# A change to a kernel

A Trainium2 kernel in raw Bass. Each change is traced through the code before it is run; then its result is given, and at the end why.

## The inputs

From the reference program:

~~~python
D_MODEL = 1024
BATCH = 1
SEQ = 512
DEPTH = 2
HEAD_DIM = 64
N_ATTN_HEADS = 8
ATTN_WIDTH = N_ATTN_HEADS * HEAD_DIM
DILATED_PATTERNS = ((128, 1), (512, 4), (2048, 16))
ROPE_THETA = 10000.0
NEG_INF = -1e30
N_DELTA_HEADS = 4
DELTA_DK = 128
DELTA_DV = 128
DELTA_K_WIDTH = N_DELTA_HEADS * DELTA_DK
DELTA_V_WIDTH = N_DELTA_HEADS * DELTA_DV
DELTA_CONV = 4
DELTA_CHUNK = 64
MIX_WIDTH = ATTN_WIDTH + DELTA_V_WIDTH
IN_COLS = 3 * ATTN_WIDTH + 2 * DELTA_K_WIDTH + 2 * DELTA_V_WIDTH + 2 * N_DELTA_HEADS
D_FF = 2816
FFN_CONV = 3
EPS = 1e-6
CHUNK = 64
POOL_WIDTH = D_MODEL // 2
POOL_WINDOWS = (2, 4, 8, 16)
N_POOL_GROUPS = len(POOL_WINDOWS)
POOL_GROUP = POOL_WIDTH // N_POOL_GROUPS
ATTN_WIDTH_2 = D_MODEL - POOL_WIDTH
N_HEADS = ATTN_WIDTH_2 // HEAD_DIM
ROPE_DIM = HEAD_DIM // 4
ROPE_THETA_2 = 500000.0
IDX_HEADS = 8
IDX_DIM = 64
IDX_ROPE_DIM = IDX_DIM // 4
TOPK_MAX = 256
Q_BLOCK = 64
D_FF_2 = 4 * D_MODEL
IN_WIDTH = sum(SPLITS)
def setup_inputs(seed=0):
    out = dict(first_inputs(seed))
    for name, value in second_inputs(seed + 1).items():
        if name != "x":
            out[name + "_2"] = value
    return out
def setup_inputs(seed=0):
    import zlib
    import numpy as np
    out = dict(_drawn_inputs(seed))
    spreads = {}
    factors = {'ffn_conv_b': 3.306,
     'g_pre_mix_2': 3.429,
     'pool_scale_2': 4.934,
     'g_post_mix_2': 4.716,
     'g_pre_ffn_2': 4.478,
     'g_post_ffn_2': 5.022}
    for name, (base, spread) in spreads.items():
        noise = np.random.default_rng([zlib.crc32(name.encode()), seed]).standard_normal(out[name].shape)
        drawn = base * np.exp(spread * noise) if base else spread * noise
        out[name] = __import__('jax').numpy.asarray(drawn.astype(out[name].dtype))
    for name, factor in factors.items():
        out[name] = (out[name] * factor).astype(out[name].dtype)
    return out
~~~

## The kernel

This version passes the check below. Parts that the changes do not touch are left out, as marked.

~~~python
from contextlib import ExitStack
import math
import numpy as np
import concourse.bass as bass
from concourse import mybir
F32 = mybir.dt.float32
F32R = mybir.dt.float32r
I32 = mybir.dt.int32
ALU = mybir.AluOpType
ACT = mybir.ActivationFunctionType
AX_X = mybir.AxisListType.X
P = 128
S = 512
D = 1024
KD = D // P
NT = S // P
# ... lines 17 to 21 left out
HD = 64
HN = 4
CH = 64
# ... lines 25 to 31 left out
HCH = 16
# ... lines 33 to 38 left out
GROUPS = (28 + 16 + 2 * NJ + KD, 21 + 16 + NH2 + KD * FCHUNKS)
# ... lines 40 to 50 left out
SQ_OUT = ((16, 32), (8, 24))
# ... lines 52 to 56 left out
HALVES_IN = 18
def mixer_order():
# ... lines 59 to 76 left out
        out += [("scaled", 1, 0)] * (k == 15) + [("tile", 1, 0)] * (k == 16) + [("gated", 1, 0)] * (k == 18)
    done = 0
# ... lines 79 to 85 left out
    for m, step in enumerate(scans[1]):
# ... lines 87 to 89 left out
        done = upto
    out += fill(HALVES_IN + 6) + [("scaled", 3, 0)]
    done = HALVES_IN + 6
# ... lines 93 to 152 left out
    at, o = {}, 0
    for n, w in table:
        at[n] = (o, w)
# ... lines 156 to 160 left out
def constants():
# ... lines 162 to 166 left out
    inv = (1.0 / (np.float32(10000.0) ** (np.arange(0, HD, 2, dtype=np.float32) / np.float32(HD)))).astype(np.float32)
# ... lines 168 to 171 left out
    count = ((dist >= 0) & (dist <= 128)).astype(np.float64) + ((dist >= 0) & (dist % 4 == 0)) + ((dist >= 0) & (dist % 16 == 0))
    put("count", np.where(count > 0, np.log(np.maximum(count, 1)), NEG))
    for name, half, rot in (("turn1", 32, 64), ("turn2", 8, 16)):
# ... lines 175 to 206 left out
        self.sem = ctx.enter_context(nc.semaphore(name))
        self.per, self.credit = per, credit
    def at(self, w, k):
        return self.credit + (LAYERS * self.per[0] if w.b else 0) + w.L * self.per[w.b] + k
# ... lines 211 to 213 left out
def build(nc, d):
    ctx = ExitStack()
    with ctx:
        def sb(name, shape, dt, c=ctx):
            return c.enter_context(nc.sbuf_tensor(name, shape, dt))
        def signal(name, first, second, credit=0):
            return Signal(ctx, nc, name, (first, second), credit)
        par = sb("par", [P, PAR_W], F32)
        root = sb("root", [P, 2, 4 * NT], F32)
# ... lines 223 to 226 left out
        hH = sb("hH", [P, KD, S], F32R)
# ... lines 228 to 231 left out
        sq = sb("sq", [P, 2, S], F32)
# ... lines 233 to 268 left out
        with ExitStack() as share:
            mT2 = sb("mT2", [P, KD, S], F32, share)
# ... lines 271 to 278 left out
        with ExitStack() as share:
# ... lines 280 to 282 left out
            v2 = sb("v2", [P, NT, S], F32, share)
# ... lines 284 to 291 left out
            iw = sb("iw", [P, NT, 8], F32, share)
# ... lines 293 to 306 left out
        bank = [ctx.enter_context(nc.psum_tensor(f"bank{i}", [P, S], F32)) for i in range(8)]
        ACC = bank[0:2]
        STAT = bank[2]
        DB = bank[0:3]
# ... lines 311 to 316 stand in the diff
            pair = y // 2
            return ((PT, OA), (STAT, TRO))[pair % 2 if pair < 14 else 0][y % 2]
        SIDE = (bank[5], bank[6])
        def cst(name, a=0, b=None):
            o, n = CAT[name]
            return const[:, o + a:o + (n if b is None else b)]
        def prm(w, name, a, b):
            o = (PA2 if w.b else PA1)[name][0]
            return par[:, o + a:o + b]
# ... lines 326 to 331 left out
        acc_free = [signal(f"acc_free{b}", GROUPS[0] // 2, (GROUPS[1] + 1 - b) // 2, 1) for b in range(2)]
        piece_ready = signal("piece_ready", *PIECES)
        piece_hi = signal("piece_hi", *PIECES)
        piece_lo = signal("piece_lo", *PIECES, 2)
# ... lines 336 to 350 stand in the diff
        acc_scaled = signal("acc_scaled", 12 + 2 * NJ, 0)
        par_loaded = signal("par_loaded", 16, 16)
        par_in = signal("par_in", 1, 1)
        gates_in = signal("gates_in", 1, 1)
# ... lines 355 to 403 left out
        const_rest = ctx.enter_context(nc.semaphore("const_rest"))
        x_in = [ctx.enter_context(nc.semaphore(f"x_in{q}")) for q in range(4)]
        pos_in = ctx.enter_context(nc.semaphore("pos_in"))
        rope_sin_in = ctx.enter_context(nc.semaphore("rope_sin_in"))
# ... lines 408 to 413 stand in the diff
            return ap[:, 0:HN * CH].rearrange("p (h c) -> p h c", c=CH)
        def state_of(c):
            return sq[:, c % 3 - 1, :].rearrange("p (h c) -> p h c", c=P) if c % 3 else state[:, :, :]
        def out_stat(t, i):
# ... lines 418 to 434 left out
        MN, SUM, RS = 0, 4, 8
        PTS = ((pt1[:, 0, :], pt1[:, 1, :], *(r[:, :, :].rearrange("p h c -> p (h c)") for r in xtb)),
               (pt2[:, 0, :], pt2[:, 1, :], turn2[:, 0, :], turn2[:, 1, :]))
        def bias_of(b, i):
            if b == 0:
                return cst("count", S - P * (i + 1), S)
# ... lines 441 to 472 left out
        def pre_weight(w, half, k):
            return prm(w, "preff", k, k + 1) if half else par_next[:, k:k + 1]
# ... lines 475 to 493 left out
        def half_bank(b, h, second):
            return (ACC if b else SC)[half_at(b, h, second)[0]]
# ... lines 496 to 514 left out
        MT = (mT1, mT2)
        SQ_SUM = (rstd, sq_sum2)
        block = ctx.enter_context(nc.Block())
        @block.sync
        def _(sp):
            sp.dma_start(const[:, 0:CONST_FIRST], d["const"][:, 0:CONST_FIRST]).then_inc(const_in, 16)
            def load(w, src, i2, s):
# ... lines 522 to 524 left out
                sp.dma_start(dst, src).then_inc(loaded[s].sem, 16)
# ... lines 526 to 530 left out
            def halves(w, name, first_unit, p):
                second, j = divmod(p - HALF_OF[w.b][0], 4)
                src = d[name][bass.ds(first_unit + 2 * j, 2), :, 512 * second:512 * second + 512]
# ... lines 534 to 556 left out
            sp.wait_ge(x_ready.sem, x_ready.at(Where(1, LAYERS), 0))
# ... lines 558 to 563 left out
        def _(pool):
# ... lines 565 to 592 left out
            def piece_low(w, n, src, dst, hi, shape=lambda ap: ap):
                pool.wait_ge(piece_hi.sem, piece_hi.at(w, n + 1))
                pool.tensor_tensor(dst, shape(src), hi.bitcast(F32), ALU.subtract).then_inc(piece_lo.sem, 1)
# ... lines 596 to 606 left out
            def level(w, t, l):
                pool.tensor_tensor(eb[t % 2][:, :, 0:CH], ab[t % 2][:, :, 0:CH],
                                   over_heads(cst("level", l * CH, l * CH + CH)), ALU.mult).then_inc(lt_ready.sem, 1)
# ... lines 610 to 613 left out
            for q in range(4):
                pool.wait_ge(x_in[q], 16)
                pool.nop().then_inc(x_ready.sem, 2)
# ... lines 617 to 669 left out
            for L in range(LAYERS):
# ... lines 671 to 676 left out
                for u in range(IN2):
# ... lines 678 to 680 left out
                    if j is not None and j < N_ROT[1]:
                        bk, a = acc_of(w, u)
                        pool.wait_ge(acc_free[bk].sem, acc_free[bk].at(w, a + 1))
# ... lines 684 to 718 left out
        def _(act):
            for ring in (w_hi, unit_done, *acc_free, sq_used, sc_read, turn_done, ix_used):
                act.nop().then_inc(ring.sem, ring.credit)
            def w_high(w, i2, s):
                act.wait_ge(loaded[s].sem, loaded[s].at(w, 16 * (i2 + 1)))
                act.wait_ge(unit_done.sem, unit_done.at(w, 2 * i2 + s - 1))
                act.activation(wH[:, s, :], raw[:, s, :], ACT.Copy).then_inc(w_hi.sem, 1)
            def high_of(w, p):
                if w.b and p == WPOOL:
                    act.wait_ge(loaded[p % 2].sem, loaded[p % 2].at(w, 16 * (p // 2 + 1)))
                    act.activation(pwH[:, :], raw[:, p % 2, 0:S], ACT.Copy).then_inc(w_hi.sem, 1)
# ... lines 730 to 733 left out
            def second_high(w, half):
                p = FIRST[w.b][half] + 1
                act.wait_ge(loaded[1].sem, loaded[1].at(w, 16 * (p // 2 + 1)))
                act.activation(second_of(w, half)[0], raw[:, 1, :], ACT.Copy).then_inc(w_hi.sem, 1)
            def third_high(w, half):
# ... lines 739 to 741 left out
                act.activation(wH[:, 1, :], raw[:, 0, :], ACT.Copy).then_inc(w_hi.sem, 1)
            def fourth_high(w, half):
                p = FIRST[w.b][half] + 3
                act.wait_ge(loaded[1].sem, loaded[1].at(w, 16 * (p // 2 + 1)))
                act.activation(fourth_of(w, half)[0], raw[:, 1, :], ACT.Copy).then_inc(w_hi.sem, 1)
# ... lines 747 to 749 left out
                act.wait_ge(unit_done.sem, unit_done.at(w, 2 * i2 + s + 1))
            def piece_high(w, n, src, dst, shape=lambda ap: ap):
                act.wait_ge(piece_ready.sem, piece_ready.at(w, n + 1))
                act.activation(dst, shape(src), ACT.Copy).then_inc(piece_hi.sem, 1)
# ... lines 754 to 762 stand in the diff
                first = w.b == 0 and type(w.L) is int and w.L == 0 and half == 0
                if not first:
                    third_high(w, half)
# ... lines 766 to 773 stand in the diff
                    third_high(w, half)
                fourth_high(w, half)
                act.wait_ge(sq_used.sem, sq_used.at(w, r0 + KD))
                act.activation(sq[:, 0, :], STAT[:, :], ACT.Copy).then_inc(parts_copied.sem, 1)
                act.wait_ge(norm_summed.sem, norm_summed.at(w, half + 1))
                act.activation(root[:, 0, 0:NT], STAT[:, 0:NT], ACT.Sqrt, bias=cst("eps"),
                               scale=1.0 / (32 * D)).then_inc(norm_root.sem, 1)
                if half == 0:
                    act.activation(par[:, :], par_next[:, :], ACT.Copy).then_inc(par_in.sem, 1)
# ... lines 783 to 786 left out
                act.activation(rstd[:, :], STAT[:, :], ACT.Copy).then_inc(rstd_ready.sem, 1)
            def turn_input(w, j, i2, s, bank_i, scale):
                unit_wait(w, i2, s)
                act.wait_ge(turn_done.sem, turn_done.at(w, j - 1))
                src = THIRD if 2 * i2 + s == 2 else ACC[bank_i]
                act.activation(turn_src(w.b, j), src[:, :], ACT.Copy,
                               scale=scale).then_inc(acc_free[bank_i].sem, 1)
            def attention(w, n):
                q, k, v, sc, _, ao, st, _, n0 = ATT[w.b]
                pt = PTS[w.b]
                if n < 32:
                    act.wait_ge(nmin.sem, nmin.at(w, n + 1))
                    wd = P * (att_step(n)[1] + 1)
                    act.activation(sc[:, n % 2, 0:wd], sc[:, n % 2, 0:wd], ACT.Exp,
                                   bias=st[:, MN + n % 4:MN + n % 4 + 1], scale=-1.0,
                                   accum_out=st[:, SUM + n % 4:SUM + n % 4 + 1]).then_inc(prob.sem, 1)
                m = n - 1
                if 0 <= m < 32:
# ... lines 805 to 808 left out
                    act.activation(pt[m % 4][:, 0:wd], PT[:, 0:wd], ACT.Copy).then_inc(pt_copied.sem, 1)
                if n % 8 == 2 and n >= 10:
# ... lines 811 to 814 left out
                    act.activation(ao, OA[:, :], ACT.Copy).then_inc(sum_copied.sem, 1)
                if w.b and n % 8 == 2 and n >= 10:
                    f = (n - 10) // 8
                    piece_high(w, N_ATT2 + f, piece[:, f % 2, :], att_place(w, f, hH), heads)
            def first_half(w, h):
                p, (bk, a) = HALF_OF[w.b][0] + h // 2, half_at(w.b, h, 0)
# ... lines 821 to 824 left out
                act.activation(MT[w.b][:, h, :], half_bank(w.b, h, 0)[:, :], ACT.Copy).then_inc(acc_free[bk].sem, 1)
                if h % 2:
                    high_of(w, p + 2)
            def second_halves(w):
                for h in range(KD):
# ... lines 830 to 842 stand in the diff
                act.wait_ge(gate_a.sem, gate_a.at(w, 1))
                act.activation(gcol(E1, E1 + 16), gcol(AX, AX + 16), ACT.Exp, scale=-1.0)
                act.activation(gv[:, EBV:EBV + 16].rearrange("p (t h) -> p t h", h=4),
                               gv[:, BA:BA + 32].rearrange("p (t c) -> p t c", c=8)[:, :, 0:4], ACT.Exp, scale=-1.0)
                act.activation(gcol(EA, EA + 4), prm(w, "alog", 0, 4), ACT.Exp)
                act.drain()
                act.activation(gcol(SP_, SP_ + 16), gcol(E1, E1 + 16), ACT.Ln, bias=cst("one"))
# ... lines 850 to 852 left out
            def rope_angles():
                act.wait_ge(rope_sin_in, 1)
                act.activation(rope2[:, 1, :], angles(2), ACT.Sin)
                act.activation(rope2[:, 0, :], angles(3), ACT.Sin, bias=cst("halfpi"), scale=-1.0)
# ... lines 857 to 860 left out
            for L in range(LAYERS):
                w = Where(0, L)
                norm(w, 0)
                for u in range(24):
                    slots = ATT_AT.get(u + 1, ())
                    if u < 12:
# ... lines 867 to 876 left out
                        continue
# ... lines 878 to 881 left out
                    act.activation(xconv(c), ACC[u % 2][:, :], ACT.Copy,
                                   scale=prm(w, "dconv", 4 * c + 3, 4 * c + 4)).then_inc(conv_in.sem, 1)
# ... lines 884 to 886 left out
                    act.wait_ge(acc_free[u % 2].sem, acc_free[u % 2].at(w, u // 2 + 1))
                    act.activation(tanh_of(c), xconv(c), ACT.Tanh, scale=0.5).then_inc(tanh_done.sem, 1)
# ... lines 889 to 893 left out
                for kind, a, k in ORDER:
# ... lines 895 to 898 left out
                    elif kind == "l2":
# ... lines 900 to 904 left out
                        act.activation(l2_stat(a), l2_stat(a), ACT.Exp, bias=cst(("qscale", "kscale")[a]),
                                       scale=-0.5).then_inc(l2_rstd.sem, 1)
                    elif kind == "piece":
# ... lines 908 to 911 left out
                        act.wait_ge(acc_free[a % 2].sem, acc_free[a % 2].at(w, 13 + a // 2))
# ... lines 913 to 923 left out
                    elif kind == "pre":
                        for t in (2 * a, 2 * a + 1):
                            e = ev_pre(t, k)
                            free = d_free[e % 3]
# ... lines 928 to 933 left out
                            elif k == 4:
                                act.activation(xb[t % 2][:, :, 0:CH], by_chunk(DB[e % 3]), ACT.Copy).then_inc(free.sem, 1)
                            elif k in (5, 8, 11, 14, 17):
                                act.activation(mb[t % 2][:, :, 0:CH], by_chunk(DB[e % 3]), ACT.Copy).then_inc(free.sem, 1)
                            elif k == 21:
                                act.activation(dv[:, :, t * P:t * P + P], heads(DB[e % 3][:, :]), ACT.Copy).then_inc(free.sem, 1)
                            elif k == 22:
                                for p0, src in ((0, DB[e % 3]), (CH, SIDE[t % 2])):
                                    last = act.activation(dk[:, :, t * P + p0:t * P + p0 + CH], by_chunk(src), ACT.Copy)
                                last.then_inc(free.sem, 1)
                    elif kind == "out":
# ... lines 945 to 951 left out
                        act.activation(out_stat(a, 1), out_stat(a, 1), ACT.Exp, scale=-0.5).then_inc(out_rstd.sem, 1)
# ... lines 953 to 958 left out
                def hidden_pair(i, q, banks=ACC, units=((0, 0), (1, 0)), late=False):
                    i2 = i * 2 + q + 18
                    for s in range(2):
# ... lines 962 to 965 left out
                        act.activation(mT1[:, 2 * q + s, :], banks[s][:, :], ACT.Identity,
                                       bias=prmd(w, "fbias", i * 4 + 2 * q + s),
                                       scale=prmd(w, "fconv", i * 12 + 6 * q + 3 * s + 2)).then_inc(glu_in.sem, 1)
# ... lines 969 to 971 left out
                        if s == 0:
                            act.wait_ge(acc_free[0].sem, acc_free[0].at(w, i2 + 5))
# ... lines 974 to 993 left out
            for L in range(LAYERS):
                w = Where(1, L)
                norm(w, 0)
                for u in range(IN2):
                    for y in (2 * pair + h for pair in IX_AT.get(u, ()) for h in range(2)):
# ... lines 999 to 1001 left out
                        act.activation(ir[:, y % 4, 0:wd], index_bank(y)[:, 0:wd], ACT.Relu,
                                       scale=HD ** -0.5).then_inc(ix_relu.sem, 1)
# ... lines 1004 to 1024 left out
                def hidden(c, i, s):
                    bk, n = (33 + s) % 2, N_HID2 + HCH * c + s
                    act.wait_ge(acc_free[bk].sem, acc_free[bk].at(w, i + 12 * c + 18 + s + 1))
                    act.wait_ge(piece_lo.sem, piece_lo.at(w, i * 2 + n - 1))
                    act.activation(piece[:, s, :], relu[:, s, :], ACT.Square).then_inc(piece_ready.sem, 1)
                    act.activation(hidH2[:, bass.ds(i * 2 + s, 1), :], relu[:, s, :],
                                   ACT.Square).then_inc(piece_hi.sem, 1)
                hidden(0, 0, 0)
                hidden(0, 0, 1)
                for c in range(FCHUNKS):
# ... lines 1035 to 1038 left out
                    for k in range(KD):
                        bk = (49 + k) % 2
                        next_high(w, k + 23 + 16 * c, 0)
                        if c == FCHUNKS - 1 and k == KD - 1:
                            second_high(next_layer(w), 0)
                        unit_wait(w, k + 23 + 16 * c, 1)
# ... lines 1045 to 1052 stand in the diff
        @block.vector
        def _(dve):
            def new_piece(w, n):
                dve.wait_ge(piece_lo.sem, piece_lo.at(w, n - 1))
            def low(w, half, k):
                dve.wait_ge(h_high.sem, h_high.at(w, KD * half + k + 1))
                dve.scalar_tensor_tensor(hL[:, k, :], x[:, k, :], pre_weight(w, half, k), hH[:, k, :].bitcast(F32),
# ... lines 1060 to 1072 stand in the diff
                    dve.tensor_tensor(x[:, k, :], x[:, k, :], scaled, ALU.add).then_inc(x_ready.sem, 1)
                if after:
                    lows(*after)
            def lows(w, half):
                for k in range(KD):
                    low(w, half, k)
                dve.wait_ge(norm_root.sem, norm_root.at(w, half + 1))
                dve.reciprocal(rtok[:, :], root[:, 0, 0:NT]).then_inc(norm_inv.sem, 1)
# ... lines 1081 to 1084 left out
            def sum_output(w, half, of_bank=None):
                r0 = SQ_OUT[w.b][half]
                for k in range(KD):
                    if of_bank:
                        of_bank(k)
                    if 1 <= k < KD - 1:
                        dve.wait_ge(sq_ready.sem, sq_ready.at(w, r0 + k + 1))
# ... lines 1092 to 1108 stand in the diff
                                         ALU.mult).then_inc(dn_act.sem, 1)
            def normalise(w, i, h):
                tile = (dq, dk)[i][:, h, :]
                dve.wait_ge(l2_rstd.sem, l2_rstd.at(w, 2 - i))
# ... lines 1113 to 1117 left out
            def norm_scales(w):
                dve.wait_ge(rstd_ready.sem, rstd_ready.at(w, 1))
                dve.wait_ge(par_in.sem, par_in.at(w, 1))
                source = (rope2[:, 0, :], rope2[:, 1, :]) if w.b else (cst("cos1"), cst("sin1"))
                for to, table in zip(rope_r(w.b), source):
# ... lines 1123 to 1126 left out
            def unit_scaled(w, u, out, sem, banks=ACC):
                dve.wait_ge(unit_done.sem, unit_done.at(w, u + 1))
                dve.tensor_tensor(out, banks[u % 2][:, :], rstd[:, :], ALU.mult).then_inc(sem, 1)
            def turn_finish(w, j):
# ... lines 1131 to 1133 left out
                if j < N_ROT[w.b]:
# ... lines 1135 to 1141 left out
                    dve.tensor_tensor(turn_dst(w.b, j), t1, t2, ALU.add).then_inc(turn_done.sem, 1)
                    dve.drain()
                else:
                    f = j - N_ROT[w.b]
                    dve.tensor_tensor(ATT[w.b][2][:, :, f * P:f * P + P], heads(SC[j % 2][:, :]),
                                      rtok[:, :].unsqueeze(2).broadcast_to([P, NT, P]),
                                      ALU.mult).then_inc(turn_done.sem, 1)
            def attention(w, n):
# ... lines 1150 to 1163 left out
                if 0 <= m < 32:
# ... lines 1165 to 1167 left out
                    dve.reciprocal(st[:, r:r + 1], st[:, SUM + c:SUM + c + 1]).then_inc(rsum.sem, 1)
# ... lines 1169 to 1177 left out
            def convolve(w, c):
                u = c + 12
                dve.wait_ge(conv_in.sem, conv_in.at(w, c + 1))
                for lag in (1, 2, 3):
                    last = dve.scalar_tensor_tensor(xconv(c)[:, lag:S], ACC[u % 2][:, 0:S - lag],
# ... lines 1183 to 1186 left out
                last.then_inc(acc_free[u % 2].sem, 1)
# ... lines 1188 to 1225 left out
            def delta_pre(w, t, k):
                e = ev_pre(t, k)
                full, psum, free = heads(DB[e % 3][:, :]), by_chunk(DB[e % 3]), d_free[e % 3].sem
# ... lines 1229 to 1235 left out
                if k == 0:
                    dve.wait_ge(gr_exp.sem, gr_exp.at(w, t + 1))
                    for p0 in (0, CH):
                        ch = slice(p0, p0 + CH)
                        last = dve.tensor_tensor(eb[t % 2][ch, :, 0:CH], DB[e % 3][ch, :].rearrange(
                            "p (h c) -> p h c", c=P)[:, :, ch],
                            cst("causal")[ch, :].unsqueeze(1).broadcast_to([CH, HN, CH]), ALU.add)
                    last.then_inc(free, 1)
                    dve.drain()
                    dve.tensor_tensor(E, E, per_head(tile4(SM, t), CH), ALU.subtract).then_inc(e_in.sem, 1)
                elif k == 1:
                    dve.wait_ge(e_ready.sem, e_ready.at(w, t + 1))
                    dve.tensor_tensor(A, psum, E, ALU.mult).then_inc(free, 1)
                elif k == 2:
                    dve.tensor_tensor(A, psum, A, ALU.mult).then_inc(free, 1)
                elif k == 3:
                    dve.tensor_tensor(qkT[:, t, :, 0:CH], psum, E, ALU.mult).then_inc(free, 1)
# ... lines 1253 to 1257 left out
                    dve.tensor_tensor(XT, over_heads(cst("unit")), E, ALU.subtract).then_inc(xt_ready.sem, 1)
                elif k in (6, 9, 12, 15):
                    dve.tensor_tensor(X, X, psum, ALU.subtract).then_inc(free, 1)
                elif k in (7, 10, 13, 16, 18):
                    dve.tensor_tensor(XT, XT, psum, ALU.subtract).then_inc(free, 1)
                elif k == 19:
                    dve.tensor_tensor(kdec[:, t, :, :], full, per_head(tile4(KD_, t)), ALU.mult)
                    dve.tensor_tensor(wide_a, full, per_head(tile4(BG, t)), ALU.mult)
                    dve.drain().then_inc(free, 1)
                elif k == 20:
                    dve.tensor_tensor(wide, full, per_head(tile4(HB, t)), ALU.mult).then_inc(free, 1)
# ... lines 1269 to 1322 left out
            for L in range(LAYERS):
# ... lines 1324 to 1326 left out
                for u in range(24):
# ... lines 1328 to 1332 left out
                    if u >= 12:
                        unit_scaled(w, u, ACC[u % 2][:, :], acc_scaled.sem)
# ... lines 1335 to 1354 left out
                for kind, a, k in ORDER:
                    if kind == "att":
                        attention(w, a)
                    elif kind == "zout":
                        unit_scaled(w, 24 + a, zT[:, a, :], acc_free[a % 2].sem, SC)
# ... lines 1360 to 1379 left out
                def hidden_pair(i, q, banks=ACC):
                    for s in range(2):
# ... lines 1382 to 1386 left out
                        for lag in (1, 2):
                            last = dve.scalar_tensor_tensor(
# ... lines 1389 to 1393 left out
                        last.then_inc(acc_free[s].sem, 1)
# ... lines 1395 to 1406 left out
            def index_score(w, y):
# ... lines 1408 to 1412 left out
                else:
                    dve.scalar_tensor_tensor(score, r, iw[:, i, h:h + 1], score, ALU.mult,
                                             ALU.add).then_inc(ix_used.sem, 1)
# ... lines 1416 to 1448 left out
            def pool_window(w, g):
                win = 2 << g
                u = pu[:, g % 2, :]
                unit_scaled(w, POOL_U + g, u, acc_free[(POOL_U + g) % 2].sem)
                dve.drain()
                src = u
                for step in range(g + 1):
# ... lines 1456 to 1459 left out
                    src = dst
                other = sc2[:, (g + 1) % 2, 0:win]
                dve.tensor_tensor(other, src[:, 0:win], cst("icnt", 0, win), ALU.mult)
                new_piece(w, N_PD2 + g)
                dve.scalar_tensor_tensor(piece[:, g % 2, :], src, 1.0 / win, u, ALU.mult, ALU.subtract)
# ... lines 1465 to 1467 left out
            for L in range(LAYERS):
# ... lines 1469 to 1495 left out
                def hidden(c, i, s, third=False):
                    bk = (33 + s) % 2
                    src = THIRD if third else ACC[bk]
                    dve.wait_ge(unit_done.sem, unit_done.at(w, i * 2 + 30 + 32 * c + s + 1))
                    dve.wait_ge(piece_hi.sem, piece_hi.at(w, i * 2 + N_HID2 + HCH * c + s - 1))
                    dve.scalar_tensor_tensor(relu[:, s, :], src[:, :], 0.0, rstd[:, :], ALU.max,
                                             ALU.mult).then_inc(acc_free[bk].sem, 1)
# ... lines 1503 to 1505 left out
                for c in range(FCHUNKS):
                    with dve.Fori(2 - 2 * c, HCH // 2) as i:
                        for s in range(2):
                            hidden(c, i, s)
# ... lines 1510 to 1516 stand in the diff
        def _(pe):
            pe.wait_ge(warm_in, 1)
            for _ in range(36):
                pe.matmul(WARM[:, 0:P], eb[0][:, 0, :], eb[0][:, 0, :], start=True, stop=True)
            pe.wait_ge(const_in, 16)
            ident = cst("ident")
            def unit(w, i2, s, bk, a2, tiles, rhs_hi, rhs_lo, first=True, last=True, pieces=None, w0=0, done=True,
                     out=None, between=(), whole=(0, 0), after={}, own=None):
                pe.wait_ge(w_lo.sem, w_lo.at(w, 2 * i2 + s + 1))
                if first and out is None:
                    pe.wait_ge(acc_free[bk].sem, acc_free[bk].at(w, a2))
                for k in range(tiles):
# ... lines 1529 to 1533 left out
                    for j, (wt, rhs) in enumerate(((hi, rhs_hi(k)), (lo, rhs_hi(k)), (hi, rhs_lo(k)))):
                        mm = pe.matmul((out or ACC[bk])[:, :], wt[:, c:c + P], rhs, start=first and k == 0 and j == 0,
                                       stop=last and k == tiles - 1 and j == 2)
                    for n, small in enumerate(between):
# ... lines 1538 to 1541 left out
                if done is None:
                    return mm
                mm.then_inc(unit_done.sem, 1)
            def h_hi(k):
                return hH[:, k, :]
            def h_lo(k):
                return hL[:, k, :]
            def token_sums(out, squares, **group):
# ... lines 1550 to 1562 stand in the diff
            def first_three(w, i2, banks, a2, half):
                for s in range(2):
                    pe.wait_ge(w_lo.sem, w_lo.at(w, 2 * i2 + s + 1))
                    pe.wait_ge(acc_free[banks[s]].sem, acc_free[banks[s]].at(w, a2[s]))
                three = (wH[:, 0, :], wL[:, 0, :]), second_of(w, half), (wH[:, 1, :], wL[:, 1, :])
                out = ACC[banks[0]], ACC[banks[1]], THIRD
                late = w.b == 0 and w.L == 0 and half == 0
                def high_step(k, u):
                    for j, wt in enumerate(three[u]):
                        pe.matmul(out[u][:, :], wt[:, k * P:k * P + P], hH[:, k, :], start=k == 0 and j == 0, stop=False)
# ... lines 1573 to 1600 left out
            def norm_parts(w, half):
                r0 = SQ_NORM[w.b][half]
                for k in range(KD):
                    pe.wait_ge(sq_ready.sem, sq_ready.at(w, r0 + k + 1))
                    q = 32 * (k % 4)
                    mm = pe.matmul(STAT[q:q + 32, :], cst("ones", 0, 32), MT[w.b][:, k, :], start=k < 4, stop=k >= 4)
                mm.then_inc(sq_used.sem, KD)
            def norm_sums(w, half):
                pe.wait_ge(parts_copied.sem, parts_copied.at(w, half + 1))
                add_token_sums(STAT, sq[:, 0, :], True, True).then_inc(norm_summed.sem, 1)
            def norm_scale(w, half):
                pe.wait_ge(norm_inv.sem, norm_inv.at(w, half + 1))
                spread_tokens(STAT, rtok).then_inc(norm_spread.sem, 1)
# ... lines 1614 to 1625 stand in the diff
                else:
                    pe.wait_ge(l2_copied.sem, l2_copied.at(w, c))
                pe.wait_ge(sq_ready.sem, sq_ready.at(w, 8 + c + 1))
                pe.matmul(STAT[:, :], cst("ones"), sq[:, c % 2, :], start=True, stop=True).then_inc(sq_used.sem, 1)
# ... lines 1630 to 1639 left out
            def turn(w, j):
                src = turn_src(w.b, j)
                bk, a = acc_of(w, unit_of_turn(w.b, j))
                pe.wait_ge(acc_free[bk].sem, acc_free[bk].at(w, a + 1))
                if j < N_ROT[w.b]:
                    pe.matmul(SC[j % 2][:, :], cst("turn2" if w.b else "turn1"), src, start=True,
                              stop=True).then_inc(turned.sem, 1)
                else:
                    for t in range(NT):
                        tr = pe.transpose(SC[j % 2][:, t * P:t * P + P], src[:, t * P:t * P + P], ident)
# ... lines 1650 to 1656 left out
            def narrow_turn(w):
                for t in range(NT):
                    tr = pe.matmul(OA[:, t * 8:t * 8 + 8], gates_place(w.b)[:, t * P:t * P + P], cst("fold"),
                                   start=True, stop=True)
                tr.then_inc(gates_done.sem, 1)
            def keep_warm(free, n):
                for _ in range(n):
                    pe.matmul(free[:, 0:P], cst("ones"), ident, start=True, stop=True)
# ... lines 1665 to 1676 left out
            def half_step(w, h, k, second):
                p, (bk, a) = HALF_OF[w.b][second] + h // 2, half_at(w.b, h, second)
                out = half_bank(w.b, h, second)
                if k == 0:
                    if h % 2 == 0:
                        pe.wait_ge(w_lo.sem, w_lo.at(w, p + 1))
                    pe.wait_ge(acc_free[bk].sem, acc_free[bk].at(w, a))
# ... lines 1684 to 1686 left out
                elif h == 0 and k == 0:
                    pe.wait_ge(piece_lo.sem, piece_lo.at(w, N_DN1 + NT if second else N_ATT1 + 4))
# ... lines 1689 to 1699 left out
            def gate_step(w, h, k):
                u = 24 + h
                if k == 0:
                    pe.wait_ge(w_lo.sem, w_lo.at(w, u + 1))
                    pe.wait_ge(sc_read.sem, sc_read.at(w, 32))
                    pe.wait_ge(acc_free[h % 2].sem, acc_free[h % 2].at(w, u // 2))
# ... lines 1706 to 1764 left out
            def delta_small(w):
                pe.wait_ge(g_ready.sem, g_ready.at(w, 1))
                for b in range(2):
                    pe.wait_ge(acc_free[b].sem, acc_free[b].at(w, 12))
# ... lines 1769 to 1777 left out
            def delta_pre(w, t, k):
# ... lines 1779 to 1799 left out
                for h in range(HN):
# ... lines 1801 to 1808 left out
                    for p0 in (0, CH):
                        ch, cols = slice(p0, p0 + CH), slice(t * P + p0, t * P + p0 + CH)
# ... lines 1811 to 1876 left out
            for L in range(LAYERS):
# ... lines 1878 to 1924 left out
                with pe.Fori(0, KD // 2) as i:
                    for m in range(2):
                        for u in range(3):
                            y = 3 * m + u
                            unit(w, i * 3 + 40 + y // 2, y % 2, m, i + 44, min(8, NJ - 8 * u),
                                 lambda k, u=u: hidH1[:, 8 * u + k, :], lambda k, u=u: hidL1[:, 8 * u + k, :],
                                 first=u == 0, last=u == 2, pieces=N_HID1 + 8 * u if m == 0 else None)
                output_sum(w, 1)
            with pe.Fori(0, LAYERS) as L:
# ... lines 1934 to 1964 left out
                for c in range(FCHUNKS):
# ... lines 1966 to 1968 left out
                    with pe.Fori(0, KD // 2) as i:
                        for m in range(2):
                            for s in range(2):
                                unit(w, i * 2 + 23 + 16 * c + m, s, (49 + m) % 2, i + 12 * c + 26 + m, KD,
                                     lambda k, s=s: hidH2[:, 8 * s + k, :], lambda k, s=s: hidL2[:, 8 * s + k, :],
                                     first=s == 0, last=s == 1,
# ... lines 1975 to 2037 left out
~~~

## The check

Each version is built for the chip and then run in the instruction-level simulator with its race detector on. The run must end, and the outputs must be finite and agree with the reference within bounds. A version can fail by a data race, a semaphore race, a deadlock, NaN or inf, wrong values, a read of memory that it has not written, or a refusal by the build. The simulator fills memory that was never written with NaN and refuses most reads of bytes that still belong to an earlier tile. The race detector takes semaphore waits and drains, with what follows from them, as order. Queue order serves between TensorE's matmuls and transposes, except in the row-tile case below; on another engine it does not order a compute instruction's write after an earlier compute instruction's read, whatever the distance. It also counts as data races, when nothing orders them, two engines on one PSUM bank and 32-partition quadrant, reads included; two matmuls from different row tiles of one tiling mode into one bank and quadrant; and two Pool instructions in which different Q7 cores both read or both write the same 16 partitions, the cores being counted from each operand's start partition. A wait on an engine's compute instruction covers its earlier compute instructions. Most reads of SBUF or PSUM bytes last written under another tensor's name are refused, padding included.

## Change 1, to the kernel above

~~~diff
--- before.py
+++ after.py
@@ -311,6 +311,7 @@
         SC = bank[3:5]
         PT, OA, TRO = bank[5:8]
         OSUM, R1, WARM = bank[5], bank[6], bank[4]
+        OSUMS = OSUM, bank[3]
         THIRD, FOURTH = bank[5], bank[7]
         MIX = (bank[2], bank[7])
         def index_bank(y):
@@ -336,15 +337,19 @@
         sq_ready = signal("sq_ready", 40, 32)
         sq_used = signal("sq_used", 40, 32, 2)
         sq_summed = signal("sq_summed", 2, 2)
+        last_add = signal("last_add", 1, 2)
+        last_sq = signal("last_sq", 2, 2)
+        sums_half = signal("sums_half", 2, 2)
         parts_copied = signal("parts_copied", 2, 2)
         norm_summed = signal("norm_summed", 2, 2)
         norm_root = signal("norm_root", 2, 2)
         norm_inv = signal("norm_inv", 2, 2)
         norm_spread = signal("norm_spread", 2, 2)
         rstd_ready = signal("rstd_ready", 2, 2)
-        out_root = signal("out_root", 2, 2)
-        out_inv = signal("out_inv", 2, 2)
-        out_spread = signal("out_spread", 2, 2)
+        out_root = signal("out_root", 4, 4)
+        out_inv = signal("out_inv", 4, 4)
+        out_spread = signal("out_spread", 4, 4)
+        x_half = signal("x_half", 2, 2)
         x_ready = signal("x_ready", 2 * KD, 2 * KD, KD)
         h_high = signal("h_high", 2 * KD, 2 * KD)
         h_low = signal("h_low", 2 * KD, 2 * KD)
@@ -408,6 +413,7 @@
         rope_ready = ctx.enter_context(nc.semaphore("rope_ready"))
         stored = ctx.enter_context(nc.semaphore("stored"))
         warm_in = ctx.enter_context(nc.semaphore("warm_in"))
+        TOKENS = (slice(0, S // 2), slice(S // 2, S))
         def heads(ap):
             return ap.rearrange("p (h c) -> p h c", c=P)
         def by_chunk(ap):
@@ -754,9 +760,22 @@
             def square(w, r, s, src, scale=1.0):
                 act.wait_ge(sq_used.sem, sq_used.at(w, r - 1))
                 act.activation(sq[:, s, :], src, ACT.Square, scale=scale).then_inc(sq_ready.sem, 1)
+            def last_squares(w, half, src, ready, count):
+                r = SQ_OUT[w.b][half] + KD - 1
+                a, b = TOKENS
+                act.wait_ge(sq_used.sem, sq_used.at(w, r - 1))
+                if ready:
+                    act.wait_ge(last_add.sem, last_add.at(w, half + 1))
+                act.activation(sq[:, 1, a], src[:, a], ACT.Square).then_inc(last_sq.sem, 1)
+                if ready:
+                    act.wait_ge(ready.sem, count)
+                act.activation(sq[:, 1, b], src[:, b], ACT.Square).then_inc(sq_ready.sem, 1)
             def output_root(w, half):
+                act.wait_ge(sums_half.sem, sums_half.at(w, half + 1))
+                act.activation(root[:, 0, 0:NT // 2], OSUM[:, 0:NT // 2], ACT.Sqrt, bias=cst("eps"),
+                               scale=1.0 / D).then_inc(out_root.sem, 1)
                 act.wait_ge(sq_used.sem, sq_used.at(w, SQ_OUT[w.b][half] + KD))
-                act.activation(root[:, 0, 0:NT], OSUM[:, 0:NT], ACT.Sqrt, bias=cst("eps"),
+                act.activation(root[:, 0, NT // 2:NT], OSUMS[1][:, NT // 2:NT], ACT.Sqrt, bias=cst("eps"),
                                scale=1.0 / D).then_inc(out_root.sem, 1)
             def norm(w, half):
                 r0 = SQ_NORM[w.b][half]
@@ -766,8 +785,12 @@
                 if half == 0:
                     act.wait_ge(par_loaded.sem, par_loaded.at(w, 16))
                 for k in range(KD):
+                    cols = TOKENS[1] if k == 0 and not first else slice(0, S)
+                    if k == 0 and not first:
+                        act.wait_ge(x_half.sem, x_half.at(w, half))
+                        act.activation(hH[:, 0, TOKENS[0]], x[:, 0, TOKENS[0]], ACT.Copy, scale=pre_weight(w, half, 0))
                     act.wait_ge(x_ready.sem, x_ready.at(w, KD * (half - 1) + k + 1))
-                    act.activation(hH[:, k, :], x[:, k, :], ACT.Copy,
+                    act.activation(hH[:, k, cols], x[:, k, cols], ACT.Copy,
                                    scale=pre_weight(w, half, k)).then_inc(h_high.sem, 1)
                     act.activation(MT[w.b][:, k, :], x[:, k, :], ACT.Square).then_inc(sq_ready.sem, 1)
                 if first:
@@ -830,13 +853,19 @@
                     bk, a = half_at(w.b, h, 1)
                     if h == KD - 1:
                         second_high(w, 1)
+                    if h == KD - 1:
+                        last_squares(w, 0, MT[w.b][:, h, :], acc_free[bk], acc_free[bk].at(w, a + 1))
+                        continue
                     act.wait_ge(acc_free[bk].sem, acc_free[bk].at(w, a + 1))
                     square(w, SQ_OUT[w.b][0] + h, h % 2, MT[w.b][:, h, :])
                     if h % 2 and h < KD - 1:
                         high_of(w, HALF_OF[w.b][1] + h // 2 + 2)
             def out_unit(w, k, s, j2, half, bank_i):
                 unit_wait(w, j2, s)
-                square(w, SQ_OUT[w.b][half] + k, k % 2, ACC[bank_i][:, :])
+                if k == KD - 1:
+                    last_squares(w, half, ACC[bank_i][:, :], None, 0)
+                else:
+                    square(w, SQ_OUT[w.b][half] + k, k % 2, ACC[bank_i][:, :])
                 act.activation(MT[w.b][:, k, :], ACC[bank_i][:, :], ACT.Copy)
                 act.drain().then_inc(acc_free[bank_i].sem, 1)
             def gate_functions(w):
@@ -1045,8 +1074,12 @@
                         if c == 0:
                             act.activation(mT2[:, k, :], ACC[bk][:, :], ACT.Copy).then_inc(acc_free[bk].sem, 1)
                         else:
-                            act.wait_ge(acc_free[bk].sem, acc_free[bk].at(w, k // 2 + 12 * c + 26 + k % 2 + 1))
-                            square(w, SQ_OUT[1][1] + k, k % 2, mT2[:, k, :])
+                            freed = acc_free[bk].at(w, k // 2 + 12 * c + 26 + k % 2 + 1)
+                            if k == KD - 1:
+                                last_squares(w, 1, mT2[:, k, :], acc_free[bk], freed)
+                            else:
+                                act.wait_ge(acc_free[bk].sem, freed)
+                                square(w, SQ_OUT[1][1] + k, k % 2, mT2[:, k, :])
                         if c == 0 or k < KD - 1:
                             next_high(w, k + 23 + 16 * c, 1)
                 output_root(w, 1)
@@ -1060,13 +1093,21 @@
                                          ALU.mult, ALU.subtract).then_inc(h_low.sem, 1)
             def residual(w, half, name, after):
                 m = MT[w.b]
-                dve.wait_ge(out_root.sem, out_root.at(w, half + 1))
-                dve.reciprocal(root[:, 1, 0:NT], root[:, 0, 0:NT]).then_inc(out_inv.sem, 1)
-                dve.wait_ge(out_spread.sem, out_spread.at(w, half + 1))
+                for part in range(2):
+                    tok = slice(NT // 2 * part, NT // 2 * part + NT // 2)
+                    dve.wait_ge(out_root.sem, out_root.at(w, 2 * half + part + 1))
+                    dve.reciprocal(root[:, 1, tok], root[:, 0, tok]).then_inc(out_inv.sem, 1)
                 if after and after[1] == 0:
                     dve.wait_ge(par_loaded.sem, par_loaded.at(after[0], 16))
-                for k in range(KD):
-                    scaled = OSUM[:, :] if k == 0 else m[:, k, :]
+                for part, cols in enumerate(TOKENS):
+                    dve.wait_ge(out_spread.sem, out_spread.at(w, 2 * half + part + 1))
+                    dve.scalar_tensor_tensor(OSUM[:, cols], m[:, 0, cols], prm(w, name, 0, 1), R1[:, cols],
+                                             ALU.mult, ALU.mult)
+                dve.drain()
+                for cols, done in zip(TOKENS, (x_half, x_ready)):
+                    dve.tensor_tensor(x[:, 0, cols], x[:, 0, cols], OSUM[:, cols], ALU.add).then_inc(done.sem, 1)
+                for k in range(1, KD):
+                    scaled = m[:, k, :]
                     dve.scalar_tensor_tensor(scaled, m[:, k, :], prm(w, name, k, k + 1), R1[:, :],
                                              ALU.mult, ALU.mult)
                     dve.drain()
@@ -1092,17 +1133,24 @@
                         first = sq[:, 0, :] if k == 1 else SQ_SUM[w.b][:, :]
                         dve.tensor_tensor(SQ_SUM[w.b][:, :], first, sq[:, k % 2, :],
                                           ALU.add).then_inc(sq_used.sem, 2 if k == 1 else 1)
-                        dve.drain()
-                dve.drain().then_inc(sq_summed.sem, 1)
+                        if k < KD - 2:
+                            dve.drain()
+                        else:
+                            dve.drain().then_inc(sq_summed.sem, 1)
+            def add_out(w, half, k, bank_, free):
+                m = MT[w.b]
+                if k < KD - 1:
+                    dve.tensor_tensor(m[:, k, :], m[:, k, :], bank_[:, :], ALU.add).then_inc(free.sem, 1)
+                else:
+                    for cols, done in zip(TOKENS, (last_add, free)):
+                        dve.tensor_tensor(m[:, k, cols], m[:, k, cols], bank_[:, cols], ALU.add).then_inc(done.sem, 1)
             def add_half(w, h):
                 p, (bk, a) = HALF_OF[w.b][1] + h // 2, half_at(w.b, h, 1)
-                m = MT[w.b]
                 if h % 2:
                     dve.wait_ge(unit_done.sem, unit_done.at(w, p + 1))
                 else:
                     dve.wait_ge(half_done.sem, half_done.at(w, 4 + h // 2 + 1))
-                dve.tensor_tensor(m[:, h, :], m[:, h, :], half_bank(w.b, h, 1)[:, :],
-                                  ALU.add).then_inc(acc_free[bk].sem, 1)
+                add_out(w, 0, h, half_bank(w.b, h, 1), acc_free[bk])
             def silu(w, c):
                 dve.wait_ge(tanh_done.sem, tanh_done.at(w, c + 1))
                 dve.scalar_tensor_tensor((dq, dk, dv)[c // 4][:, c % 4, :], tanh_of(c), 1.0, xconv(c), ALU.add,
@@ -1510,7 +1558,7 @@
                 def add_chunk(k):
                     bk = (49 + k) % 2
                     dve.wait_ge(unit_done.sem, unit_done.at(w, 46 + 32 * (FCHUNKS - 1) + 2 * k + 2))
-                    dve.tensor_tensor(mT2[:, k, :], mT2[:, k, :], ACC[bk][:, :], ALU.add).then_inc(acc_free[bk].sem, 1)
+                    add_out(w, 1, k, ACC[bk], acc_free[bk])
                 sum_output(w, 1, add_chunk)
                 residual(w, 1, "postff", layer_after(w))
         @block.tensor
@@ -1550,13 +1598,13 @@
                 for t in range(NT):
                     mm = pe.matmul(out(t), squares[:, t * P:t * P + P], cst("ones", 0, 1), **group)
                 return mm
-            def add_token_sums(bank_, squares, first, last):
-                for t in range(NT):
+            def add_token_sums(bank_, squares, first, last, tiles_=range(NT)):
+                for t in tiles_:
                     mm = pe.matmul(bank_[:, t:t + 1], squares[:, t * P:t * P + P], cst("ones", 0, 1),
-                                   start=first and t == 0, stop=last and t == NT - 1)
+                                   start=first and t == tiles_[0], stop=last and t == tiles_[-1])
                 return mm
-            def spread_tokens(bank_, inv):
-                for t in range(NT):
+            def spread_tokens(bank_, inv, tiles_=range(NT)):
+                for t in tiles_:
                     mm = pe.matmul(bank_[:, t * P:t * P + P], inv[:, t:t + 1].broadcast_to([P, P]), ident,
                                    start=True, stop=True)
                 return mm
@@ -1614,12 +1662,18 @@
             def output_sum(w, half):
                 r0 = SQ_OUT[w.b][half]
                 pe.wait_ge(sq_summed.sem, sq_summed.at(w, half + 1))
-                add_token_sums(OSUM, SQ_SUM[w.b], True, False)
+                tiles_ = range(NT // 2), range(NT // 2, NT)
+                for part in range(2):
+                    add_token_sums(OSUMS[part], SQ_SUM[w.b], True, False, tiles_[part])
+                pe.wait_ge(last_sq.sem, last_sq.at(w, half + 1))
+                add_token_sums(OSUM, sq[:, 1, :], False, True, tiles_[0]).then_inc(sums_half.sem, 1)
                 pe.wait_ge(sq_ready.sem, sq_ready.at(w, r0 + KD))
-                add_token_sums(OSUM, sq[:, (KD - 1) % 2, :], False, True).then_inc(sq_used.sem, 1)
-                pe.wait_ge(out_inv.sem, out_inv.at(w, half + 1))
-                spread_tokens(R1, root[:, 1, :]).then_inc(out_spread.sem, 1)
-                keep_warm(WARM, 10)
+                add_token_sums(OSUMS[1], sq[:, 1, :], False, True, tiles_[1]).then_inc(sq_used.sem, 1)
+                for part in range(2):
+                    pe.wait_ge(out_inv.sem, out_inv.at(w, 2 * half + part + 1))
+                    spread_tokens(R1, root[:, 1, :], range(NT // 2 * part, NT // 2 * part + NT // 2)).then_inc(
+                        out_spread.sem, 1)
+                keep_warm(WARM, 8)
             def l2_sum(w, c):
                 if c == 0:
                     pe.wait_ge(rstd_ready.sem, rstd_ready.at(w, 1))
~~~

### Trace

1. The hunks, in order.
- `OSUMS = OSUM, bank[3]` adds a second sum bank beside bank 5. R1 stays bank 6 and WARM stays bank 4.
- New semaphores `last_add`, `last_sq`, `sums_half`, `x_half`; `out_root`, `out_inv`, `out_spread` go from 2 to 4 per layer.
- `TOKENS` gives columns 0:256 and 256:512.
- ACT: `last_squares` writes sq[:,1,:] in two halves; `output_root` takes two square roots, from bank 5 columns 0:2 and bank 3 columns 2:4; `norm` copies tile 0 of x into hH in halves.
- `second_halves`, `out_unit` and the final FFN loop call `last_squares` for k = 7.
- DVE: `residual` splits the reciprocal, the scaling of tile 0 and its add; `sum_output` signals sq_summed after k = 6; `add_out` splits the last add.
- PE: `add_token_sums` and `spread_tokens` take a tile range; `output_sum` runs in two parts; keep_warm goes from 10 to 8.

2. Counts. `last_add` is declared (1, 2). In block 0 only half 0 passes through `add_out`, since half 1 uses `out_unit` with `ready` None: one increment. In block 1 both halves pass through it: two. `last_sq`, `sums_half` and `x_half` each get one per half. `out_root` gets two per half, and `residual` waits for `2 * half + part + 1`: 1, 2, then 3, 4. The counts close.

3. Could the new waits form a cycle? PE in `output_sum` waits sq_summed (DVE, after k = 6), then last_sq (ACT). ACT's first half waits last_add, which DVE issues in `add_out` for k = 7 after unit_done, an increment that PE issued earlier in its stream. ACT's second half waits the free signal, which DVE issues next. PE then gives sums_half, ACT gives out_root 1, DVE gives out_inv 1. PE meanwhile gives sq_used, ACT out_root 2, DVE out_inv 2. Each wait points at an earlier link, so these lines run forward.

4. sq slot 1. The last square is r = r0 + 7 and waits `sq_used.at(w, r - 1)`, which with credit 2 means squares 0 to 5 are used. The previous holder of slot 1 is k = 5, so overwriting is covered. PE reads columns 0:256 after last_sq while ACT writes columns 256:512; the SBUF bytes are disjoint.

5. Is SQ_SUM complete when PE reads it? With KD = 8, k = 6 is the last trip that adds, and `dve.drain().then_inc(sq_summed.sem, 1)` follows it. Trips 1 to 5 keep a plain drain. One increment per half, after the last write.

6. The two sum banks. `add_token_sums(OSUMS[part], SQ_SUM, True, False, tiles_[part])` starts bank 5 at t = 0 and bank 3 at t = 2, each with start on its first tile only. The Trainium skill's PSUM page states that the clearing flag acts on a whole bank and quadrant, so separate banks keep one part from clearing the other. ACT's first root reads bank 5 after `sums_half`, and PE's next matmuls go to bank 3: no shared bank there. ACT's second root reads bank 3 after `sq_used` reaches r0 + 8 + 2, which requires PE's last increment. Closed.

7. Is bank 3 free in block 0, where `half_bank` takes SC = bank[3:5]? DVE's read of h = 6 precedes the drain behind sq_summed. The read of h = 7 does not, and `half_at` is left out, so which bank it uses is undecided here.

8. Now the spread. PE runs
`pe.wait_ge(out_inv.sem, out_inv.at(w, 2 * half + part + 1))` and `spread_tokens(R1, root[:, 1, :], range(...))` for part 0, then part 1. Part 0 writes R1 columns 0:256, part 1 columns 256:512. Both are in bank 6: 512 fp32 fill one 2 KiB bank. The matmuls write all 128 partitions, hence all four quadrants.

9. DVE runs both reciprocals first, raising out_inv to 1 and then 2 (half 0 of the first layer). Only then does it wait `out_spread` >= 1 and execute `scalar_tensor_tensor(OSUM[:, cols], m[:, 0, cols], ..., R1[:, cols], ...)` on columns 0:256 of bank 6. out_spread reaches 1 with the last matmul of part 0.

10. Does any line keep PE's part 1 off bank 6 during that read? PE's only gate for part 1 is out_inv >= 2, already given by DVE before its read. PE does not wait on the DVE read. DVE's wait for `out_spread` >= 2 comes in the loop's second trip, after the first read is issued. So PE's matmuls for tiles 2 and 3 and DVE's read of tiles 0 and 1 are unordered in both directions.

11. Could the drains between help? `dve.drain()` stands after both scalings, on DVE only; the par_loaded wait concerns a DMA. Neither orders PE. In time the overlap is natural: when out_spread hits 1, out_inv is likely already 2, and PE goes straight on to part 1 while DVE starts reading.

12. Different columns do not help. The Trainium skill's PSUM page says that a TensorE write against a VectorE access in one bank and quadrant collides even at disjoint columns, and the check counts that as a data race. Before the change one out_spread followed all four matmuls, so DVE read a finished bank.

13. Operands of the scaling: m is SBUF, R1 is the only PSUM tensor input, the output is bank 5. ACT's read of bank 5 ended before out_root, and PE's last write there before sums_half, so that write is ordered. The add `x + OSUM` follows a drain and has one PSUM input. Legal.

14. `norm`: the early hH copy waits `x_half.at(w, half)`. For half 1 this is the first `x_half` of that layer; for half 0 it is the total of the layers before. x[:,0,0:256] is written by then, and ACT's second copy waits x_ready. This order holds, and with `first` the whole tile is copied.

15. Weighing: counts, banks 5 and 3 and the halved squares hold in the printed lines, apart from the unseen `half_at`. The fault is bank 6: PE's second spread against DVE's first read of R1, with nothing ordering them, in the first layer's first output norm. It exists on every schedule as an unordered pair and is met before any output could be compared. The forecast is a data race by PSUM bank conflict.

Verdict before the run: it fails with a data race (chance of passing: 4 in 100).

### Result

The version failed with a data race.

~~~text
PsumBankConflict: PSUM bank conflict (core 0): DVE READ(bank6) and the earlier PE WRITE(bank6) both use PSUM bank 6, partitions 0-31, and nothing orders them: the earlier instruction is PE instruction #2029 and engine DVE is only synchronized with PE instructions through #2027.
Prior Instruction I-12009 :  PE Matmult out=[dt.float32@bank6_set+384:[[512, 128], [1, 128]]] in=[dt.float32@const_set:[[2720, 128], [1, 128]], dt.float32@root_set+19:[[32, 128], [0, 128]]] start_tensor_calc=True stop_tensor_calc=True tile_size=(128, 128) tile_position=(0, 0)  update:S[out_spread]++1
Current Instruction I-6302 : DVE TensorScalarPtr wait:S[out_spread]>=1 out=[dt.float32@bank5_set:[[512, 128], [1, 256]]] in=[dt.float32@mT1_set:[[4096, 128], [1, 256]], dt.float32@par_set+8:[[336, 128], [1, 1]], dt.float32@bank6_set:[[512, 128], [1, 256]]] op0=AluOpType.mult reverse0=False op1=AluOpType.mult reverse1=False apply_transpose=False is_tensor_scalar_addr=False is_scalar_tensor_tensor=True is_tensor_tensor_scan=False negate_second_output=False 
~~~

## Trying a fix

Steps 8 to 12 already found this fault. PE #2029 is the part 1 spread of tile 3 (`root_set+19`, `bank6_set+384`); I-6302 is the DVE scaling of columns 0:256, ordered only through #2027, the last matmul of part 0. DVE must wait for both parts before touching R1.

~~~diff
--- before.py
+++ after.py
@@ -1100,6 +1100,6 @@
                 if after and after[1] == 0:
                     dve.wait_ge(par_loaded.sem, par_loaded.at(after[0], 16))
-                for part, cols in enumerate(TOKENS):
-                    dve.wait_ge(out_spread.sem, out_spread.at(w, 2 * half + part + 1))
+                dve.wait_ge(out_spread.sem, out_spread.at(w, 2 * half + 2))
+                for cols in TOKENS:
                     dve.scalar_tensor_tensor(OSUM[:, cols], m[:, 0, cols], prm(w, name, 0, 1), R1[:, cols],
                                              ALU.mult, ALU.mult)
~~~

The count 2 * half + 2 is reached only after the part 1 matmuls, so every DVE read of bank 6 follows both spreads. PE needs only out_inv, which DVE raises twice before this wait, so no cycle forms. All semaphore counts and the split sums, squares and adds stay. The remaining risk is bank 3 in phases whose lines are left out, which the first fault could have hidden; it is moderate. Chance of passing: 85 in 100.

The patched version passed the check.

The run confirms that one wait for `2 * half + 2` before the first read of `R1` cures the conflict; the patched version was not run on a chip. It gives up the overlap of DVE's first scaling with PE's second spread. The wait for both parts is not the only possible cure: the two spreads could lie in different banks, or PE could wait for DVE's first read before the second spread. Both scalings of tile 0 now wait for the same count, while `x_half` still comes before `x_ready`. No run tested the other hunks alone, so the pass does not prove each of them.

## Why change 1 failed

The deciding rule is on the Trainium skill's PSUM page: two engines on one bank and quadrant collide even at disjoint columns. The kernel before the split had one `out_spread` after all four matmuls, so DVE began its reads of `R1` when PE had finished with the bank.

A chip would be harmed whenever the accesses overlap: that page reports an error status, and mostly wrong data for the reader. This kernel was not run on a chip.

The trace in hindsight. Step 10 decided it, with steps 8, 9 and 12 for the bank, the order on DVE and the rule; these four hold.

Step 7 rested on a left-out line, `half_at`. The patched version keeps `OSUMS` with bank 3, so the check raises no objection there. No second fault was named. The early `x_half` copy, the `sq_summed` move and the split squares are also kept by the patched version.

To carry over. When one PSUM result is split into parts signalled separately, check that the engine reading the first part is ordered against the writes of the later parts, or that the parts lie in different banks or different 32-partition quadrants. Disjoint columns of one bank and quadrant do not separate TensorE from VectorE.
